# A change to a kernel

A Trainium2 kernel in raw Bass. Each change is traced through the code before it is run; then its result is given, and at the end why.

## The inputs

From the reference program:

~~~python
D_MODEL = 2048
BATCH = 1
SEQ = 256
DEPTH = 2
HEAD_DIM = 128
N_HEADS = D_MODEL // HEAD_DIM
A_Q_HEADS = N_HEADS // 2
A_KV_HEADS = A_Q_HEADS // 4
A_HALF_WINDOW = 128
B_HEADS = N_HEADS - A_Q_HEADS
B_CONFIGS = ((128, 1), (512, 4), (2048, 16))
C_HEADS = N_HEADS
GRID_W = 64
NA_KH = 8
NA_KW = 16
RMS_EPS = 1e-5
NEG = -1e30
A_Q_COLS = A_Q_HEADS * HEAD_DIM
A_KV_COLS = A_KV_HEADS * HEAD_DIM
B_COLS = B_HEADS * HEAD_DIM
AB_WIDTH = A_Q_COLS + B_COLS
AB_SPLITS = (A_Q_COLS,
             A_Q_COLS + A_KV_COLS,
             A_Q_COLS + 2 * A_KV_COLS,
             A_Q_COLS + 2 * A_KV_COLS + B_COLS,
             A_Q_COLS + 2 * A_KV_COLS + 2 * B_COLS,
             A_Q_COLS + 2 * A_KV_COLS + 3 * B_COLS)
AB_IN_COLS = A_Q_COLS + 2 * A_KV_COLS + 3 * B_COLS + AB_WIDTH
C_WIDTH = C_HEADS * HEAD_DIM
C_IN_COLS = 4 * C_WIDTH
DEPTH_2 = 1
POOL_WINDOWS = (2, 4, 8, 16)
POOL_GROUPS = 4
POOL_GROUP_DIM = D_MODEL // 16
GDN_HEAD_DIM = 128
GDN_CONV = 4
def setup_inputs(seed=0):
    out = dict(first_inputs(seed))
    for name, value in second_inputs(seed + 1).items():
        if name != "x":
            out[name + "_2"] = value
    return out
def setup_inputs(seed=0):
    import zlib
    import numpy as np
    out = dict(_drawn_inputs(seed))
    spreads = {}
    factors = {'ln_ab': 7.675,
     'sink_a': 4.877,
     'ln_c': 8.0,
     'rpb_c': 4.262,
     'norm1_w_2': 3.823,
     'pool_b_2': 64.0,
     'gdn_norm_w_2': 23.605,
     'lru_conv_b_2': 10.573,
     'lru_ba_2': 200.0,
     'lru_bx_2': 198.16,
     'norm2_w_2': 12.386,
     'final_norm_w_2': 22.687,
     'pool_scale_2': 7.782}
    for name, (base, spread) in spreads.items():
        noise = np.random.default_rng([zlib.crc32(name.encode()), seed]).standard_normal(out[name].shape)
        drawn = base * np.exp(spread * noise) if base else spread * noise
        out[name] = __import__('jax').numpy.asarray(drawn.astype(out[name].dtype))
    for name, factor in factors.items():
        out[name] = (out[name] * factor).astype(out[name].dtype)
    return out
~~~

## The kernel

This version passes the check below. Parts that the changes do not touch are left out, as marked.

~~~python
from contextlib import ExitStack
import concourse.bass as bass
from concourse import mybir
F32, FR = mybir.dt.float32, mybir.dt.float32r
ALU, ACT, AX_X = mybir.AluOpType, mybir.ActivationFunctionType, mybir.AxisListType.X
P = 128
S = 256
D = 2048
NT = S // P
NK = D // P
PANEL = 512
QK = 4
# ... lines 13 to 68 left out
def program(nc, a):
    ctx = ExitStack()
    with ctx:
# ... lines 72 to 82 left out
        ident = sb("ident", [P, P])
# ... lines 84 to 97 left out
        acc = ctx.enter_context(nc.psum_tensor("acc", [P, 2, 2 * PANEL], F32))
        aux = ctx.enter_context(nc.psum_tensor("aux", [P, 4, PANEL], F32))
# ... lines 100 to 144 left out
        x_back_mm, x_back, x_even = sem("x_back_mm"), sem("x_back"), sem("x_even")
# ... lines 146 to 150 left out
            sem(n) for n in ("gw_high", "gw_low", "gates_out", "gates_turned"))
        ff_conv, ff_gelu, ff_scaled, ff_val, ff_split, final_landed = (
            sem(n) for n in ("ff_conv", "ff_gelu", "ff_scaled", "ff_val", "ff_split", "final_landed"))
        T = lambda b: work[:, 2 * b:2 * b + 2, :]
        E = lambda b: work[:, 4 + 2 * b:6 + 2 * b, :]
        PT = lambda b: work[:, 8 + 2 * b:10 + 2 * b, :]
        AB_K = lambda n: 16 + n // 4 if n < 8 else n + 12 if n < 12 else n + 16
        AB_V = lambda n: 18 + n // 4 if n < 8 else n + 16 if n < 12 else n + 20
        key_tile = lambda layer, n: n + 16 if layer else AB_K(n)
        value_tile = lambda layer, n: n + 32 if layer else AB_V(n)
        needs = lambda layer, n: AT_C + 3 * (n // 4) + 3 if layer else AB_NEEDS[n // 4]
        Vn = lambda b: work[:, 20 + b, :].rearrange("p (k d) -> p k d", k=NT)
        bias = lambda b: work[:, 22 + 2 * b:24 + 2 * b, :]
        cmask = work[:, 26:28, :]
        flat_work, flat_aux = work[:].rearrange("p a s -> p (a s)"), aux[:].rearrange("p a s -> p (a s)")
        def windows(flat, tile):
            at, skip = (tile * S, 0) if tile == 0 else (tile * S - 192, 192)
            return flat[:, at:at + 2 * (S + KEYS_AT)].rearrange("p (t s) -> p t s", t=NT)[:, :, skip:skip + KEYS]
        window = lambda t: slice(t * KEYS_AT, t * KEYS_AT + KEYS)
        keys_of = lambda layer, t: window(t) if layer else slice(0, S)
        by_column = lambda v: v.rearrange("p (r c) -> p c r", r=GRID_H)
        in_columns = lambda v: v.rearrange("p (c r) -> p c r", r=GRID_H)
        from_columns = lambda v: v.rearrange("p a (c r) -> p a r c", r=GRID_H)
        in_rows = lambda v: v.rearrange("p a (r c) -> p a r c", r=GRID_H)
        ss, var, std, rstd = small[:, 0:2], small[:, 2:4], small[:, 4:6], small[:, 6:8]
        parts = gates[:, 156:164].rearrange("p (t i) -> p t i", t=NT)
        parts_f = gates[:, 164:172].rearrange("p (t i) -> p t i", t=NT)
        ss_f, two_var, two_std, two_rstd = small[:, 20:22], small[:, 8:12], small[:, 12:16], small[:, 16:20]
        mx = lambda b: small[:, 8 + 8 * b:10 + 8 * b]
        nm = lambda b: small[:, 10 + 8 * b:12 + 8 * b]
        rs = lambda b: small[:, 12 + 8 * b:14 + 8 * b]
        es = lambda b: small[:, 14 + 8 * b:16 + 8 * b]
        den = lambda b: small[:, 24 + 4 * b:26 + 4 * b]
        rden = lambda b: small[:, 26 + 4 * b:28 + 4 * b]
        xt = proj[:, 48:64, :]
        lnf = proj[:, 48:56, :].rearrange("p a s -> p (a s)")
        final_gain = work[:, 16:24, :].rearrange("p a s -> p (a s)")
        by_token = lambda v: v.rearrange("p (t a) s -> p t (a s)", t=NT)
        x_f = by_token(proj[:, 0:16, :])
        late = lambda m: ff_x[:, 4 * m:4 * m + 4, :, :].rearrange("p k a s -> p k (a s)")
        LAST = slice((N_OUT - 1) * PANEL, N_OUT * PANEL)
        LEFT, PIECES = slice(0, 768), (slice(768, 1408), slice(1408, D))
        scaled_tokens = lambda n: token_scale[:].unsqueeze(1).broadcast_to([P, n, S])
        wide = lambda v: v.rearrange("p k n -> p (k n)").rearrange("p (k n) -> p k n", n=S)
        flipped = lambda p, by_token: sum(p > v for v in by_token) % 2
        ahead = lambda p, by_token: sum(p > v for v in by_token)
        by_head = lambda bank, t: acc[:, bank, t * PANEL:(t + 1) * PANEL].rearrange("p (a d) -> p a d", a=4)
        turned_v = lambda layer, n: layer == 0 and n == 0
        token_v = lambda layer, n: proj[:, value_tile(layer, n), :].rearrange("p (k d) -> p k d", k=NT)
        halves = lambda h: acc[:, h, :].rearrange("p (j a s) -> p j a s", j=2, a=2)
        tiles = lambda first, n: proj[:, first:first + n, :]
        blocks = lambda first, n: proj[:, first:first + n // 2, :].rearrange("p a (b s) -> p (a b) s", b=2)
        wblocks = lambda first, n: work[:, first:first + n // 2, :].rearrange("p a (b s) -> p (a b) s", b=2)
        consts = wblocks(20, 16)
        const = lambda i: consts[:, i, :]
        lru_w = wblocks(6, 12)
        counts = work[:, 12:16, :]
        pool_a, pool_b = work[:, 16:20, :], work[:, 0:3, :]
        gate_w = small[:, 64:256]
        flat_proj = proj[:].rearrange("p a s -> p (a s)")
        first_gain = flat_proj[:, 48 * S - NK:48 * S]
        gw_hi, gw_lo = ff_hi[:, 0, 0:192], ff_hi[:, 1, 0:192]
        gates_t = work[0:12, 5, :]
        inv_norm = lambda x: small[:, 8 + 8 * x:16 + 8 * x]
        eps = small[:, 62:63]
        by_head_tile = lambda v: v.rearrange("p (h t) -> p t h", t=NT)
        inv_q, inv_k = small[:, 8:20], by_head_tile(small[:, 20:32])
        go_norm, inv_q2 = small[:, 64:76], small[:, 76:88]
        decay_rows = lambda h: wblocks(26 + h % 2, 2)
        a_log, dt_bias, exp_a_log, c_neg, c_pos = (small[:, 32 + 6 * i:38 + 6 * i] for i in range(5))
        by_tile = lambda v: v.rearrange("p (t h) -> p t h", t=NT)
        g_x, g_u, g_w, g_eq, g_q, g_rc = (gates[:, 18 * i:18 * i + 18] for i in range(6))
        g_log, g_beta, g_cum, g_ncum = (by_tile(gates[:, 108 + 12 * i:120 + 12 * i]) for i in range(4))
        g_rest, g_nbeta = gates[:, 18:24], by_tile(gates[:, 36:48])
        g_beta1, g_beta2 = by_tile(gates[:, 54:66]), by_tile(gates[:, 66:78])
        bV = blocks(SPARE0, 12)
        gB, gX, gXT = blocks(Q0, 12), blocks(K0, 12), blocks(V0, 12)
        gU = blocks(CONV0 + 12, 12)
        gBm, gW1 = blocks(CONV0, 12), blocks(GR0, 12)
        gram = lambda h: wblocks(2 * h, 4)
        u_bank, carry_bank = acc[:, 1, :], aux[:, 0:2, :].rearrange("p b n -> p (b n)")
        norm_bank = lambda j: aux[:, 3, :] if j == 2 else acc[:, 1, j * PANEL:(j + 1) * PANEL]
        acc_bank = lambda i: acc[:, i // 2, (i % 2) * PANEL:(i % 2 + 1) * PANEL]
        half_bank = lambda g: (aux[:, 3, :] if g == 2 else acc_bank(2 + g)).rearrange("p (a b) -> p a b", a=4)
        upper, lower = slice(0, P // 2), slice(P // 2, P)
        blocks_of = lambda v, r: v.rearrange("p m (n a b) -> p m n a b", a=2, b=2 << r)
        even = lambda v, r: blocks_of(v, r)[:, :, :, 0, :]
        odd = lambda v, r: blocks_of(v, r)[:, :, :, 1, :]
        packed = lambda v, r: v.rearrange("p m (n b) -> p m n b", b=2 << r)
        x_bank = lambda g: acc_bank(0) if g == 0 else aux[:, 3, :]
        v_bank = lambda g: acc_bank((1, 0, 2)[g])
        def row_of(vector, n):
            return bass.AP(tensor=vector.tensor, offset=0, ap=[[0, P], [1, n]])
        block = ctx.enter_context(nc.Block())
        def paired(eng, n, body, straight=1):
            for i in range(straight):
                body(i, i % 2)
            pairs = (n - straight) // 2
            if pairs:
                with eng.Fori(0, pairs) as r:
                    body(2 * r + straight, straight % 2)
                    body(2 * r + (straight + 1), straight % 2 ^ 1)
            if n % 2 == 0:
                body(n - 1, 1)
        @block.sync
        def _(sp):
            def load(gp, dst, src, chunks=range(4)):
                for c in chunks:
                    sp.wait_ge(lo_ready, 4 * gp - 3 + c)
                    sp.dma_start(dst(c), src(c)).then_inc(raw_landed[c], 16)
            def up_piece(w, col):
                return lambda c: w[c % 2 * (D // 2):(c % 2 + 1) * (D // 2), bass.ds(col + c // 2 * S, S)
                                   ].rearrange("(k p) n -> p k n", p=P)
            def load_up(gp, w, col):
                load(gp, lambda c: wide(raw[:, c]), up_piece(w, col))
            def load_down(gp, w, col, row0=0, chunks=range(4)):
                load(gp, lambda c: raw[:, c], lambda c: w[bass.ds(row0 + c * 512, 512), bass.ds(col, PANEL)
                                                         ].rearrange("(k p) n -> p k n", p=P), chunks)
            def outs(w, gp0):
                with sp.Fori(0, N_OUT) as q:
                    load_down(q + gp0, w, q * PANEL)
            x_rows = a["x"].rearrange("(t p) d -> p t d", p=P)
            def load_x(i):
                cols = slice(i * PANEL, (i + 1) * PANEL)
                sp.dma_start(resid[:, :, cols], x_rows[:, :, cols]).then_inc(x_landed[i], 16)
            def load_middle():
                for out, src in (
                        (work[:, 20:26, :], a["mid_consts"]),
                        (consts[:, M_POOLW:M_POOLW + POOL_G, :], a["pool_w_2"].rearrange("g c d -> c g d")),
                        (lru_w[:, 0:LRU_B, :], a["lru_wa_2"].rearrange("g c d -> c g d")),
                        (lru_w[:, LRU_B:2 * LRU_B, :], a["lru_wx_2"].rearrange("g c d -> c g d")),
                        (counts, a["counts"])):
                    sp.dma_start(out, src).then_inc(mid_landed, 16)
            def load_small():
                for out, src in (
                        (gate_w.rearrange("p (k n) -> p k n", k=NK),
                         a["w_in_2"][:, IN2_GATES:IN2_GATES + 12].rearrange("(k p) n -> p k n", p=P)),
                        (a_log, row_of(a["gdn_a_log_2"], GDN_H)),
                        (dt_bias, row_of(a["gdn_dt_bias_2"], GDN_H))):
                    sp.dma_start(out, src).then_inc(mid_landed, 16)
            def load_first(c, k0, n, landed):
                row = c * 512 + k0 * P
                sp.dma_start(raw[:, c, k0:k0 + n, :],
                             a["w_in_ab"][row:row + n * P, AB_PANELS[0][0]:AB_PANELS[0][0] + PANEL
                                          ].rearrange("(k p) n -> p k n", p=P)).then_inc(landed, 16)
            def load_xt(i):
                sp.dma_start(xt[:, 4 * i:4 * i + 4, :],
                             a["xt"][i * PANEL:(i + 1) * PANEL, :].rearrange("(k p) s -> p k s", p=P)
                             ).then_inc(xt_landed[i], 16)
            for k in range(QK):
                load_first(0, k, 1, piece_landed[k] if k < QK - 1 else raw_landed[0])
            for i in range(1, 3):
                load_xt(i)
                load_first(i, 0, 2, piece_landed[i + 2])
                load_first(i, 2, 2, raw_landed[i])
            load_xt(3)
            load_first(3, 0, QK, raw_landed[3])
            sp.dma_start(ident[:], a["ident"]).then_inc(ident_landed, 16)
            first_up = lambda chunks: load(1, lambda c: wide(raw[:, c]), up_piece(a["w_in_ab"], AB_PANELS[1][0]), chunks)
            first_up((0,))
            load_x(0)
            load_x(1)
            first_up((1,))
            load_x(2)
            load_x(3)
            for i in range(3):
                rows = a[f"rows{i}"]
# ... lines 318 to 366 left out
        def _(act):
# ... lines 368 to 593 left out
            def middle():
                f = nc.scalar.activation
                bank4 = lambda v: v.rearrange("p (a b) -> p a b", a=4)
# ... lines 597 to 602 left out
                def turned_inverse(g):
                    act.wait_ge(x_turned, g + 1)
                    copy(gXT[:, 4 * g:4 * g + 4, :], bank4(x_bank(g))).then_inc(x_copied, 1)
# ... lines 606 to 612 left out
                def first_product(r, g):
                    act.wait_ge(w1_ready, 3 * r + g + 1)
                    copy(gW1[:, 4 * g:4 * g + 4, :], bank4(aux[:, g, :])).then_inc(w1_out, 1)
                def packed_product(r, g):
                    act.wait_ge(w1_ready, 3 * r + g + 1)
                    copy(gW1[upper, 4 * g:4 * g + 4, upper], bank4(aux[upper, g, 0:2 * P])).then_inc(w1_out, 1)
                def even_columns(r, g):
                    act.wait_ge(x_next, 3 * r + g - 2)
                    copy(packed(gBm[:, 4 * g:4 * g + 4, lower], r), even(gXT[:, 4 * g:4 * g + 4, :], r)).then_inc(x_even, 1)
# ... lines 622 to 639 left out
                for g in range(3):
                    act.wait_ge(w1_ready, 3 * 5 + g + 1)
                    copy(gW1[upper, 4 * g:4 * g + 4, lower], bank4(aux[:, g, :])[upper, :, lower]).then_inc(w1_out, 1)
# ... lines 643 to 788 left out
        def _(dve):
# ... lines 790 to 850 left out
            def diagonal(k, scale):
                if k > 0:
                    dve.wait_ge(scale_mm, k)
                tt(scale_diag[:], ident[:].unsqueeze(1).broadcast_to([P, NT, P]),
# ... lines 855 to 964 left out
            def low(layer, j):
                dve.wait_ge(y_hi, 4 * layer + j + 1)
                four = slice(4 * j, 4 * j + 4)
                out, y, hi = ff_lo[:, four, :], proj[:, four, :], ff_hi[:, four, :].bitcast(F32)
# ... lines 969 to 1090 left out
                            ins = stt(gB[:, 2 * h + t, :], cum(t), -1.0, const(M_NAT), ALU.mult, ALU.add)
                    ins.then_inc(decay_arg, 1)
                if 6 <= p < 9 and c == 1:
                    if p == 6:
                        dve.wait_ge(pool_mm, 1)
                    else:
                        dve.wait_ge(decay_cum, p - 6)
                    for h in (2 * (p - 6), 2 * (p - 6) + 1):
                        for t in range(NT):
                            ins = ts(decay_rows(h)[:, t, :], const(M_LE), g_log[:, t, h:h + 1], None, ALU.mult)
                    ins.then_inc(decay_in, 1)
                if 6 <= p < 9 and c == 3:
                    x = p - 6
                    dve.wait_ge(ss_ready, x + 1)
                    ts(inv_norm(x), aux[:, 1, 8 * x:8 * x + 8], 1e-6, None, ALU.add).then_inc(ss_eps, 1)
                if p >= 7 and c == 1:
                    x = p - 7
                    dve.wait_ge(ss_root, x + 1)
                    chain.link(nc.vector.reciprocal(inv_norm(x), inv_norm(x)))
                    if x == 1:
                        chain.link(ts(inv_q, inv_q, SCALE, None, ALU.mult))
                        chain.link(tt(inv_q2, inv_q, inv_q, ALU.mult))
                        chain.link(ts(inv_q2, inv_q2, 1.0 / P, None, ALU.mult))
                    if x == 2:
                        chain.link(tt(g_beta1, g_beta, inv_k, ALU.mult))
                        chain.link(tt(g_beta2, g_beta1, inv_k, ALU.mult))
                        ts(g_nbeta, g_beta2, -1.0, None, ALU.mult).then_inc(beta_ready, 1)
                if 20 <= at < 38 and at != 23:
                    conv_qkv(at - 20)
                if at == 22:
                    conv_qkv(3)
            def middle():
                four = lambda v, g: v[:, 4 * g:4 * g + 4, :]
                bank4 = lambda v: v.rearrange("p (a b) -> p a b", a=4)
                def masked_gram(h):
                    dve.wait_ge(gram_ready, h + 1)
                    dots = aux[:, 2 + h % 2, :].rearrange("p (a b) -> p a b", a=4)
                    chain.link(tt(gram(h)[:, 3, :], dots[:, 3, :], gram(h)[:, 1, :], ALU.mult))
                    tt(gram(h)[:, 0:3, :], dots[:, 0:3, :], gram(h)[:, 0:3, :], ALU.mult)
                    for t in range(NT):
                        ins = stt(gB[:, 2 * h + t, :], aux[:, h % 2, S + t * P:S + (t + 1) * P],
                                  g_beta2[:, t, h:h + 1], gB[:, 2 * h + t, :], ALU.mult, ALU.mult)
                    ins.then_inc(gram_masked, 1)
                def mask(g, level, done):
                    tt(four(gBm, g), four(gB, g), const(level).unsqueeze(1).broadcast_to([P, 4, P]), ALU.mult
                       ).then_inc(done, 1)
                def first_inverse(g):
                    dve.wait_ge(level_first, g + 1)
                    tt(four(gX, g), ident[:].unsqueeze(1).broadcast_to([P, 4, P]), four(gBm, g), ALU.subtract
                       ).then_inc(x_init, 1)
                dve.wait_ge(decay_exp, 3)
                for h in range(4):
                    masked_gram(h)
                first_inverse(0)
                masked_gram(4)
                masked_gram(5)
                first_inverse(1)
                dve.wait_ge(gram_masked, GDN_H)
                mask(2, M_LEVEL, level_first)
                dve.wait_ge(x_init, 2)
                mask(1, M_LEVEL + 1, by_vector)
                first_inverse(2)
                dve.wait_ge(x_init, 3)
                mask(2, M_LEVEL + 1, by_vector)
                dve.wait_ge(w_used, 4 * AT_OUT2)
                to_tile(4 * IN2_PANELS[N_IN2 - 1], 1, LOW_IN2 + N_IN2 - 1)
                split(AT_OUT2, 1)
                def better(r, last=False, amid=None):
                    for g in range(3):
                        dve.wait_ge(z_ready_inv, 3 * r + g + 1)
                        if r == 0:
                            tt(four(gXT, g), four(gXT, g), bank4(aux[:, g, :]), ALU.subtract).then_inc(x_next, 1)
                        else:
                            cols = odd(four(gXT, g), r)
                            tt(cols, cols, packed(bank4(aux[:, g, :])[:, :, upper], r), ALU.subtract).then_inc(x_next, 1)
                    if amid:
                        amid()
                    for g in range(3):
                        dve.wait_ge(x_back_mm, 3 * r + g + 1)
                        if last:
                            nc.vector.tensor_copy(gX[upper, 4 * g:4 * g + 4, upper], half_bank(g)[upper, :, upper]
                                                  ).then_inc(x_back, 1)
                        else:
                            nc.vector.tensor_copy(four(gX, g)[upper], bank4(acc_bank(g))[upper]).then_inc(x_back, 1)
                def low_of(y, first, n):
                    tt(act_lo[:, first:first + n, :], y, act_hi[:, first:first + n, :].bitcast(F32), ALU.subtract
                       ).then_inc(mid_split, 1)
                dve.wait_ge(mid_hi, 1)
                better(0, amid=lambda: low_of(tiles(U0, POOL_G), 0, POOL_G))
                better(1, amid=lambda: low_of(tiles(XR0, LRU_B), POOL_G + GDN_H, LRU_B))
                for r in range(2, 4):
                    better(r)
                better(4, last=True)
                for g in range(3):
                    dve.wait_ge(z_ready_inv, 3 * 5 + g + 1)
                    corner = gXT[upper, 4 * g:4 * g + 4, lower]
                    tt(corner, corner, bank4(aux[:, g, :])[upper, :, lower], ALU.subtract).then_inc(x_next, 1)
                heads = lambda v, t: v[:, t * GDN_H:(t + 1) * GDN_H, :]
                six = lambda v: v[:, 0:GDN_H * P].rearrange("p (a b) -> p a b", a=GDN_H)
                dve.wait_ge(u_mm, 1)
                nc.vector.tensor_copy(heads(gU, 0), six(u_bank)).then_inc(u_out, 1)
                dve.wait_ge(carry_mm, 1)
                for h in range(GDN_H):
                    ins = stt(bV[:, 2 * h + 1, :], six(carry_bank)[:, h, :], g_nbeta[:, 1, h:h + 1], bV[:, 2 * h + 1, :],
                              ALU.mult, ALU.add)
                ins.then_inc(rhs_ready, 1)
                dve.wait_ge(u_mm, 2)
                nc.vector.tensor_copy(heads(gU, 1), six(u_bank)).then_inc(u_out, 1)
                split(AT_OUT2, 2)
                y = lambda j: tiles(K0 + 2 * j, 2)
                for j in range(3):
                    dve.wait_ge(go_sq, j + 1)
                    ins = nc.vector.tensor_reduce(go_norm[:, 4 * j:4 * j + 4], bank4(tiles(SQ0 + 2 * j, 2).rearrange(
                        "p a s -> p (a s)")), AX_X, ALU.add)
                chain.link(ins)
                tt(go_norm, go_norm, inv_q2, ALU.mult).then_inc(go_eps, 1)
                dve.wait_ge(go_root, 1)
                chain.link(nc.vector.reciprocal(go_norm, go_norm))
                chain.link(tt(go_norm, go_norm, inv_q, ALU.mult))
                for j in range(3):
                    tt(four(gW1, j), bank4(aux[:, j, :]),
                       go_norm[:, 4 * j:4 * j + 4].unsqueeze(2).broadcast_to([P, 4, P]), ALU.mult).then_inc(go_scaled, 1)
                def low_part(j):
                    dve.wait_ge(mid_hi, j + 2)
                    hi = act_hi[:, POOL_G + 2 * j:POOL_G + 2 * j + 2, :].bitcast(F32)
                    tt(act_lo[:, POOL_G + 2 * j:POOL_G + 2 * j + 2, :], y(j), hi, ALU.subtract).then_inc(gdn_split, 1)
                dve.wait_ge(silu_done, 6)
                for j in range(3):
                    dve.wait_ge(go_turned, j + 1)
                    stt(y(j), norm_bank(j).rearrange("p (a s) -> p a s", a=2), params[:, PR_GN:PR_GN + 1],
                        tiles(Z0 + 2 * j, 2), ALU.mult, ALU.mult).then_inc(go_y, 1)
                    if j > 0:
                        low_part(j - 1)
                low_part(2)
            def ffn():
                def gate_out(n, i, h):
                    out = work[:, bass.ds(4 * i + 2 * h, 2), :]
                    dve.wait_ge(low_copied, 2 * n + (h + 1))
                    tt(out, halves(h)[:, :, 0, :], out, ALU.add).then_inc(summed, 1)
                    dve.wait_ge(summed, 2 * n + (h + 1))
                    tt(out, out, scaled_tokens(2), ALU.mult).then_inc(evacuated, 1)
                def conv_gate(gp, g, base, i):
                    dve.wait_ge(evacuated, 2 * (gp + i) + 2)
                    chain.n = base + 8 * g + 2 * i
                    conv_rows([ff_gate[:, 4 * i + j, :] for j in range(4)], [work[:, 4 * i + j, :] for j in range(4)],
                              [lambda tap, j=j: params[:, bass.ds(PR_FFN_CONV + 48 * tap + 16 * g + 4 * i + j, 1)]
                               for j in range(4)], [None] * 4, 3).then_inc(ff_conv, 1)
                def scaled_gate(g, i):
                    def between(c):
                        if c == 0:
                            dve.wait_ge(ff_gelu, 4 * g + i + 1)
                            gate = ff_gate[:, bass.ds(4 * i, 4), :]
                            tt(gate, gate, scaled_tokens(4), ALU.mult).then_inc(ff_scaled, 1)
                    return between
                def val_out(g, n, i, h):
                    if h == 0:
                        dve.wait_ge(ff_scaled, 4 * g + i + 1)
                    gate = ff_gate[:, bass.ds(4 * i + 2 * h, 2), :]
                    val = squared[:, h, :].rearrange("p (j s) -> p j s", j=2)
                    dve.wait_ge(low_copied, 2 * n + (h + 1))
                    tt(val, halves(h)[:, :, 0, :], val, ALU.add).then_inc(summed, 1)
                    dve.wait_ge(summed, 2 * n + (h + 1))
                    tt(gate, gate, val, ALU.mult).then_inc(evacuated, 1)
                base = chain.n
                def gate_panel(g, i, first=False):
                    gp = g * N_FFN + AT_FFN
                    n = 8 * g + (i + LOW_FFN)
# ... lines 1258 to 1348 left out
            def scales_by_column(c):
                if c == 2:
                    rows = token_scale[:].rearrange("p (t n) -> p t n", t=NT)
                    chain.link(tt(scale_diag[:], rows, ident[:].unsqueeze(1).broadcast_to([P, NT, P]), ALU.mult))
# ... lines 1353 to 1396 left out
        def _(pool):
# ... lines 1398 to 1425 left out
            def level(g, mask):
                return tt(gBm[:, 4 * g:4 * g + 4, :], gB[:, 4 * g:4 * g + 4, :],
# ... lines 1428 to 1435 left out
            for r in range(1, 5):
                for g in range(3):
                    pool.wait_ge(w1_ready, 3 * r + g - 2)
                    four = lambda v: v[:, 4 * g:4 * g + 4, :]
                    tt(packed(four(gBm)[:, :, upper], r), even(four(gB), r),
                       even(consts[:, M_LEVEL + 1 + r:M_LEVEL + 2 + r, :].broadcast_to([P, 4, P]), r), mul
                       ).then_inc(level_masked, 1)
            for g in range(3):
                pool.wait_ge(w1_ready, 3 * 4 + g + 1)
                tt(gBm[:, 4 * g:4 * g + 4, upper], gB[:, 4 * g:4 * g + 4, upper],
                   const(M_LEVEL + 6)[:, upper].unsqueeze(1).broadcast_to([P, 4, P // 2]), mul).then_inc(level_masked, 1)
# ... lines 1447 to 1455 left out
        def _(pe):
# ... lines 1457 to 1533 left out
            def out_part(c, part):
                gp = AT_OUT2
                x = lambda v, k, t: v[:, 4 * OUT2_ORDER[c] + k, t * P:(t + 1) * P]
                out = lambda t: acc[:, 0, t * PANEL:(t + 1) * PANEL]
                if part == 0:
                    pe.wait_ge(mid_split, c + 1)
                    pe.wait_ge(hi_ready, 4 * gp + c + 1)
                if part == 4:
                    pe.wait_ge(lo_ready, 4 * gp + c + 1)
                if part < 4:
                    for t in range(NT):
                        mm(out(t), x(act_hi, part, t), w_hi[:, c, part, :], start=(c == 0 and part == 0), stop=False)
                        mm(out(t), x(act_lo, part, t), w_hi[:, c, part, :], start=False, stop=False)
                else:
                    for k in (2 * part - 8, 2 * part - 7):
                        for t in range(NT):
                            ins = mm(out(t), x(act_hi, k, t), w_lo[:, c, k, :], start=False, stop=False)
                if part == 5:
                    ins.then_inc(w_used, 1)
# ... lines 1553 to 1590 left out
            def turn(k, i, rows):
                if i >= 2:
                    pe.wait_ge(lo_act, 4 * k + i - 1)
                for j in range(4):
                    for t in range(NT):
                        ins = nc.tensor.transpose(aux[:, 2 * (i % 2) + j // 2, (j % 2) * S + t * P:(j % 2) * S + (t + 1) * P],
                                                  rows[:, t, (4 * i + j) * P:(4 * i + j + 1) * P], ident[:])
# ... lines 1598 to 1617 left out
            def turn_params():
# ... lines 1619 to 1621 left out
                for i in range(3):
                    n = a[f"rows{i}"].shape[0]
                    nc.tensor.transpose(aux[:, 2, at:at + n], work[0:n, i, 0:P], ident[0:n, 0:n]
# ... lines 1625 to 1641 left out
            def turn_v_and_scores(layer, n, b):
# ... lines 1643 to 1646 left out
                if turned_v(layer, n):
                    for at in range(2 * NT):
                        v = proj[:, AB_V(4 * (at // NT)), :]
                        ins = nc.tensor.transpose(aux[:, 2, at * P:(at + 1) * P],
                                                  v[:, at % NT * P:(at % NT + 1) * P], ident[:])
# ... lines 1652 to 1659 left out
            def turn_probs(layer, n, b):
# ... lines 1661 to 1664 left out
                for t in range(NT):
                    for k in range(NT):
                        ins = nc.tensor.transpose(aux[:, 3, k * S + t * P:k * S + (t + 1) * P],
                                                  E(b)[:, t, k * P:(k + 1) * P], ident[:])
# ... lines 1669 to 1728 left out
            def mixers(p, c):
# ... lines 1730 to 1737 left out
                if (p, c) == (1, 0):
                    pe.wait_ge(gates_out, 1)
                    for t in range(NT):
                        ins = nc.tensor.transpose(aux[:, 0, S + 12 * t:S + 12 * t + 12],
                                                  gates_t[:, t * P:(t + 1) * P], ident[0:12, 0:12])
# ... lines 1743 to 1771 left out
                        pe.wait_ge(ss_eps, x)
                    for i in range(8):
                        ins = mm(aux[:, 1, 8 * x + i:8 * x + i + 1], work[:, 12 + i // 2, (i % 2) * P:(i % 2 + 1) * P],
                                 const(M_ONES)[:, 0:1], start=True, stop=True)
                    ins.then_inc(ss_ready, 1)
                if 6 <= p < 9 and c == 3:
                    pe.wait_ge(decay_in, p - 5)
                    if p == 6:
                        pe.wait_ge(gates_ready, 1)
                    else:
                        pe.wait_ge(decay_exp, p - 6)
                    for i in range(4):
                        ins = mm(aux[:, 0, i * P:(i + 1) * P], const(M_ONES), decay_rows(i // 2)[:, i % 2, :],
                                 start=True, stop=True)
                    ins.then_inc(decay_cum, 1)
            def middle():
                pe.wait_ge(silu_done, 3)
                pe.wait_ge(decay_exp, 3)
                for h in range(GDN_H):
                    q, k = proj[:, CONV0 + h, :], proj[:, CONV0 + 6 + h, :]
                    if h >= 2:
                        pe.wait_ge(gram_masked, h - 1)
                    low, high = aux[:, h % 2, :], aux[:, 2 + h % 2, :]
                    for t in range(NT):
                        kt = k[:, t * P:(t + 1) * P]
                        mm(low[:, S + t * P:S + (t + 1) * P], kt, kt, start=True, stop=True)
                    mm(high[:, 0:S], k[:, 0:P], q, start=True, stop=True)
                    mm(high[:, S:S + P], k[:, P:S], q[:, P:S], start=True, stop=True)
                    mm(high[:, S + P:2 * S], k[:, 0:P], k[:, P:S], start=True, stop=True).then_inc(gram_ready, 1)
                def turn_inverse(g):
                    pe.wait_ge(x_init, g + 1)
                    for i in range(4):
                        ins = nc.tensor.transpose(x_bank(g)[:, i * P:(i + 1) * P], gX[:, 4 * g + i, :], ident[:])
                    ins.then_inc(x_turned, 1)
                def turn_values(g):
                    for m in range(4 * g, 4 * g + 4):
                        ins = nc.tensor.transpose(v_bank(g)[:, (m % 4) * P:(m % 4 + 1) * P],
                                                  proj[:, CONV0 + 12 + m // 2, (m % 2) * P:(m % 2 + 1) * P], ident[:])
                    ins.then_inc(gv_turned, 1)
                def first_product(g):
                    for i in range(4):
                        ins = mm(aux[:, g, i * P:(i + 1) * P], gBm[:, 4 * g + i, :], gXT[:, 4 * g + i, :],
                                 start=True, stop=True)
                    ins.then_inc(w1_ready, 1)
                pe.wait_ge(evacuated, 2 * AT_OUT2 - 1)
                turn_inverse(0)
                pe.wait_ge(silu_done, 4)
                turn_values(0)
                pe.wait_ge(x_copied, 1)
                pe.wait_ge(level_masked, 1)
                pe.wait_ge(gram_masked, GDN_H)
                first_product(0)
                turn_inverse(1)
                turn_values(1)
                pe.wait_ge(x_copied, 2)
                turn_inverse(2)
                pe.wait_ge(by_vector, 1)
                first_product(1)
                pe.wait_ge(x_copied, 3)
                pe.wait_ge(by_vector, 2)
                first_product(2)
                pe.wait_ge(silu_done, 5)
                pe.wait_ge(evacuated, 2 * AT_OUT2)
                turn_values(2)
                def first_better():
                    for g in range(3):
                        pe.wait_ge(w1_out, g + 1)
                        for i in range(4):
                            m = 4 * g + i
                            ins = mm(aux[:, g, i * P:(i + 1) * P], gX[:, m, :], gW1[:, m, :], start=True, stop=True)
                        ins.then_inc(z_ready_inv, 1)
                def better(r):
                    for g in range(3):
                        pe.wait_ge(level_masked, 3 * r + g - 1)
                        pe.wait_ge(x_next, 3 * r + g - 2)
                        for i in range(4):
                            m = 4 * g + i
                            ins = mm(aux[upper, g, i * P // 2:(i + 1) * P // 2], gBm[:, m, upper],
                                     odd(gXT[:, m:m + 1, :], r)[:, 0], start=True, stop=True)
                        ins.then_inc(w1_ready, 1)
                    for g in range(3):
                        pe.wait_ge(x_even, 3 * r + g - 2)
# ... lines 1854 to 1859 stand in the diff
                        for i in range(4):
                            m = 4 * g + i
                            ins = mm(aux[:, g, i * P:i * P + P // 2], gX[upper, m, :], gW1[upper, m, upper],
                                     start=True, stop=True)
                        ins.then_inc(z_ready_inv, 1)
                def last_better():
                    for g in range(3):
                        pe.wait_ge(level_masked, 3 * 5 + g - 1)
                        pe.wait_ge(x_next, 3 * 5 + g - 2)
                        for i in range(4):
                            m = 4 * g + i
                            ins = mm(aux[upper, g, i * P + P // 2:(i + 1) * P], gBm[:, m, upper], gXT[:, m, lower],
                                     start=True, stop=True)
                        ins.then_inc(w1_ready, 1)
                        for i in range(4):
                            ins = nc.tensor.transpose(half_bank(g)[upper, i, upper], gXT[upper, 4 * g + i, upper],
                                                      ident[upper, upper])
                        ins.then_inc(x_back_mm, 1)
                    for g in range(3):
                        pe.wait_ge(w1_out, 3 * 5 + g + 1)
                        pe.wait_ge(x_back, 3 * 5 + g - 2)
                        for i in range(4):
                            m = 4 * g + i
                            ins = mm(aux[upper, g, i * P + P // 2:(i + 1) * P], gX[upper, m, upper], gW1[upper, m, lower],
                                     start=True, stop=True)
                        ins.then_inc(z_ready_inv, 1)
                first_better()
                pe.wait_ge(gv_ready, 3)
# ... lines 1888 to 1895 stand in the diff
                ins.then_inc(u_mm, 1)
                out_part(0, 2)
                pe.wait_ge(u_out, 1)
                for h in range(GDN_H):
                    ins = mm(carry_bank[:, h * P:(h + 1) * P], gram(h)[:, 3, :], gU[:, h, :], start=True, stop=True)
                ins.then_inc(carry_mm, 1)
                out_part(0, 3)
                out_part(0, 4)
                pe.wait_ge(rhs_ready, 1)
                for h in range(GDN_H):
                    ins = mm(u_bank[:, h * P:(h + 1) * P], gXT[:, 2 * h + 1, :], bV[:, 2 * h + 1, :],
                             start=True, stop=True)
                ins.then_inc(u_mm, 1)
                out_part(0, 5)
                pe.wait_ge(u_out, 2)
                for h in range(GDN_H):
                    out = lambda t: aux[:, h // 2, (h % 2) * S + t * P:(h % 2) * S + (t + 1) * P]
                    mm(out(0), gram(h)[:, 0, :], gU[:, h, :], start=True, stop=True)
                    mm(out(1), gram(h)[:, 1, :], gU[:, h, :], start=True, stop=False)
                    ins = mm(out(1), gram(h)[:, 2, :], gU[:, GDN_H + h, :], start=False, stop=True)
                    if h % 2 == 1:
                        ins.then_inc(go_ready, 1)
                for part in range(4):
                    out_part(1, part)
                for j in range(3):
                    pe.wait_ge(go_scaled, j + 1)
                    for i in range(4):
                        ins = nc.tensor.transpose(norm_bank(j)[:, i * P:(i + 1) * P], gW1[:, 4 * j + i, :], ident[:])
                    ins.then_inc(go_turned, 1)
                for part in range(4, 6):
                    out_part(1, part)
            pe.wait_ge(ones_ready, 1)
            warm_up(10)
            attention_layer(0)
            deproject(AT_OUT_AB, N_OUT, ff_hi, ff_lo, lambda c: pe.wait_ge(y_lo, c + 1),
                      between=turning(1, AT_OUT_AB))
            attention_layer(1)
            deproject(AT_OUT_C, N_OUT, ff_hi, ff_lo, lambda c: pe.wait_ge(y_lo, 4 + c + 1),
                      between=turning(2, AT_OUT_C))
            panel(AT_IN2, act_x, lambda c: mixers(0, c), **first_of(2, AT_OUT_C))
            for p in range(1, N_IN2):
                panel(AT_IN2 + p, act_x, lambda c: mixers(p, c))
            middle()
            def mixed(c):
                pe.wait_ge(gdn_split, c)
            deproject(AT_OUT2, N_OUT, act_hi, act_lo, mixed, between=turning(3, AT_OUT2), order=OUT2_ORDER, begun=2)
            for g in range(FFN_GROUPS):
                gp = g * N_FFN + AT_FFN
                if g == 0:
                    panel(gp, ff_x, **first_of(3, AT_OUT2))
                else:
                    panel(gp, ff_x, after_out=True)
                for i in range(1, 8):
                    panel(gp + i, ff_x)
                deproject(gp + 8, 4 if g < FFN_GROUPS - 1 else 3, act_hi, act_lo,
                          lambda c: pe.wait_ge(ff_split, 4 * g + c + 1))
            last_panel(AT_FFN + FFN_GROUPS * N_FFN - 1)
def shape_constants():
    import numpy as np
    t = np.arange(S)
    dist = np.abs(t[:, None] - t[None, :]).astype(np.float32)
    slopes = np.exp2(-8.0 * np.arange(1, HEADS + 1, dtype=np.float32) / HEADS).astype(np.float32)
    band = np.where(dist <= 128, 0.0, NEG)
    count = sum(((t[:, None] - t[None, :]) % d == 0) & (dist <= w // 2) for w, d in ((128, 1), (512, 4), (2048, 16)))
    held = np.where(count > 0, np.log(np.maximum(count, 1)), NEG)
    bias = np.stack([-slopes[h] * dist + (band if h < A_HEADS else held) for h in range(HEADS)])
    bias = bias.reshape(HEADS, NT, P, S).transpose(0, 2, 1, 3)
    col = np.arange(GRID_W)
    start = np.clip(col - 8, 0, GRID_W - 16)
    inside = (col[None, :] >= start[:, None]) & (col[None, :] < start[:, None] + 16)
    by_column = np.repeat(np.repeat(np.where(inside, 0.0, NEG), GRID_H, 0), GRID_H, 1)
    cmask = by_column.reshape(NT, P, S).transpose(1, 0, 2)
    q = np.arange(P)
    level = [(q[:, None] // (2 * b) == q[None, :] // (2 * b)) & (q[:, None] % (2 * b) >= b) & (q[None, :] % (2 * b) < b)
             for b in (1, 2, 4, 8, 16, 32, 64)]
    nat = np.where(q[None, :] <= q[:, None], 0.0, NEG)
    mid = [*level, nat, nat.T, q[:, None] <= q[None, :], q[:, None] > q[None, :], np.ones((P, P))]
    counts = np.stack([1.0 / np.minimum(t + 1, w) for w in (2, 4, 8, 16)])
    return {
        "ident": np.eye(P, dtype=np.float32),
# ... lines 1976 to 2016 left out
~~~

## The check

Each version is built for the chip and then run in the instruction-level simulator with its race detector on. The run must end, and the outputs must be finite and agree with the reference within bounds. A version can fail by a data race, a semaphore race, a deadlock, NaN or inf, wrong values, a read of memory that it has not written, or a refusal by the build. The simulator fills memory that was never written with NaN and refuses most reads of bytes that still belong to an earlier tile. The race detector takes semaphore waits and drains, with what follows from them, as order. Queue order serves between TensorE's matmuls and transposes, except in the row-tile case below; on another engine it does not order a compute instruction's write after an earlier compute instruction's read, whatever the distance. It also counts as data races, when nothing orders them, two engines on one PSUM bank and 32-partition quadrant, reads included; two matmuls from different row tiles of one tiling mode into one bank and quadrant; and two Pool instructions in which different Q7 cores both read or both write the same 16 partitions, the cores being counted from each operand's start partition. A wait on an engine's compute instruction covers its earlier compute instructions. Most reads of SBUF or PSUM bytes last written under another tensor's name are refused, padding included.

## Change 1, to the kernel above

~~~diff
--- before.py
+++ after.py
@@ -1854,6 +1854,8 @@
                         for i in range(4):
                             ins = nc.tensor.transpose(acc_bank(g)[upper, i * P:(i + 1) * P], gBm[:, 4 * g + i, lower], ident[:])
                         ins.then_inc(x_back_mm, 1)
+                    if r in (2, 4):
+                        out_part(0, r // 2 - 1)
                     for g in range(3):
                         pe.wait_ge(w1_out, 3 * r + g + 1)
                         pe.wait_ge(x_back, 3 * r + g - 2)
@@ -1888,8 +1890,6 @@
                 for r in range(1, 5):
                     better(r)
                 last_better()
-                out_part(0, 0)
-                out_part(0, 1)
                 pe.wait_ge(x_next, 3 * 6)
                 for h in range(GDN_H):
                     ins = mm(u_bank[:, h * P:(h + 1) * P], gXT[:, 2 * h, :], bV[:, 2 * h, :], start=True, stop=True)
~~~

### Trace

1. Hunk 1 inserts, in PE `better(r)`, `out_part(0, r // 2 - 1)` for r = 2 (part 0) and r = 4 (part 1), after the three transposes that raise `x_back_mm` and before the loop that waits on `w1_out` and `x_back`. It touches `acc[:, 0, :]`, `act_hi`, `act_lo`, `w_hi`, `mid_split` and `hi_ready`. Hunk 2 removes `out_part(0, 0)` and `out_part(0, 1)` after `last_better()`. Parts 2 to 5 stay where they were.

2. Which banks does part 0 write? `out = lambda t: acc[:, 0, t * PANEL:(t + 1) * PANEL]` covers 512 fp32 columns for t = 0 and t = 1, which is two full 2 KiB banks on all 128 partitions. `acc_bank(i)` is `acc[:, i // 2, (i % 2) * PANEL:...]`, so `acc_bank(0)` is out(0), `acc_bank(1)` is out(1), and `acc_bank(2)` is the first half of `acc[:, 1]`.

3. Who else uses those banks at that point? The context of hunk 1 has `nc.tensor.transpose(acc_bank(g)[upper, i * P:(i + 1) * P], gBm[...], ident[:])` for g = 0, 1, 2, so `acc_bank(0)` and `acc_bank(1)` hold transposes on partitions 0 to 63. DVE reads them with `nc.vector.tensor_copy(four(gX, g)[upper], bank4(acc_bank(g))[upper]).then_inc(x_back, 1)`.

4. Pairing of trips: `first_better` raises no `x_back_mm`. PE r = 1 raises it to 1..3, which DVE `better(0)` awaits; PE r = 2 raises it to 4..6, for DVE `better(1)`, which waits `3 * 1 + g + 1` = 4, 5, 6 and raises `x_back` to 4, 5, 6. PE r = 4 raises 10..12 for DVE `better(3)`. `last_better` raises 13..15 for `better(4, last=True)`, which reads `half_bank(g)`: `acc_bank(2)`, `acc_bank(3)` and `aux[:, 3]`. The old place of part 0 therefore came when `acc[:, 0]` was no longer read.

5. Does anything hold part 0 until DVE has copied at r = 2? PE's next wait on that copy is `pe.wait_ge(x_back, 3 * r + g - 2)`, values 4, 5, 6, and it now comes after the inserted call. Before it, PE has waited at r = 1 only for `x_back` 1..3. At r = 2 the waits on `x_next` and `x_even` concern the copies and subtractions of `gXT`; in DVE's `better(1)` all three `x_next` increments, 4 to 6, precede the `x_back` copies.

6. Do the waits inside `out_part` close it? `pe.wait_ge(mid_split, 1)` is met by `low_of` in the `amid` of DVE `better(0)`, before even that trip's copies. `pe.wait_ge(hi_ready, 4 * gp + 1)` concerns the high part of weight chunk 0, whose producer is in omitted lines; no printed line makes it follow `x_back` 4. So nothing printed orders the matmul's write of `acc_bank(0)` after DVE's read of partitions 0 to 63.

7. The same at g = 1: DVE's copy of `acc_bank(1)`, raising `x_back` to 5, stands against out(1) of part 0. The Trainium skill's PSUM page says that a TensorE write and a VectorE read in one bank and quadrant at once are a collision, which hardware neither arbitrates nor stalls. Quadrants 0 and 1 are shared here.

8. At r = 4, part 1 has `start=False`. For `part` 1 there is no wait at all, and DVE `better(3)` reads `acc_bank(0)` and `acc_bank(1)` for `x_back` 10 and 11. PE waits for these only afterwards: a second instance of the same race.

9. Is the accumulation kept between r = 2 and r = 4? PE r = 3 transposes `gBm` into `acc_bank(0)[upper]` and `acc_bank(1)[upper]` across all 512 columns, and r = 4 does so again. Partial sums on partitions 0 to 63 from part 0 are overwritten. Even with order supplied, `acc[:, 0]` would end wrong.

10. Could it hang first? `mid_split` 1 needs only `z_ready_inv` 1..3 from `first_better`, already issued. The moved block removes no wait that `u_mm` relies on: `pe.wait_ge(x_next, 3 * 6)` remains. `act_hi` and `act_lo` for chunk 0 are guarded by the same `mid_split` wait. No cycle shows in the printed lines.

11. Ranking: the unordered PE write against the DVE read at r = 2 is met first and does not depend on the values. The wrong accumulation of step 9 follows behind it. The forecast is a data race on the PSUM banks of `acc[:, 0]`.

Verdict before the run: it fails with a data race (chance of passing: 3 in 100).

### Result

The version failed with a data race.

~~~text
PsumBankConflict: PSUM bank conflict (core 0): DVE READ(acc) and the earlier PE WRITE(acc) both use PSUM bank 0, partitions 0-31, and nothing orders them: the earlier instruction is PE instruction #6152 and engine DVE is only synchronized with PE instructions through #6142.
Prior Instruction I-12946 :  PE Matmult out=[dt.float32@acc_set:[[2048, 128], [1, 512]]] in=[dt.float32r@w_hi_set:[[4096, 128], [1, 512]], dt.float32r@act_x_set+256:[[8192, 128], [1, 128]]] start_tensor_calc=False stop_tensor_calc=False tile_size=(128, 128) tile_position=(0, 0) 
Current Instruction I-4567 : DVE TensorCopy wait:S[x_back_mm]>=4 out=[dt.float32@proj_set+2560:[[16384, 64], [1, 512]]] in=[dt.float32@acc_set:[[2048, 64], [1, 512]]]  update:S[x_back]++1
~~~

## Trying a fix

Steps 5 and 6 found it: bank 0 is `acc_bank(0)`, PE #6152 is the inserted matmul, and the DVE copy waiting on `x_back_mm` 4 knows PE only through #6142. Moving the transposes to `half_bank(g)` also removes step 9's overwriting, which a wait alone would not.

~~~diff
--- before.py
+++ after.py
@@ -1172,5 +1172,5 @@
                                                   ).then_inc(x_back, 1)
                         else:
-                            nc.vector.tensor_copy(four(gX, g)[upper], bank4(acc_bank(g))[upper]).then_inc(x_back, 1)
+                            nc.vector.tensor_copy(four(gX, g)[upper], half_bank(g)[upper]).then_inc(x_back, 1)
                 def low_of(y, first, n):
                     tt(act_lo[:, first:first + n, :], y, act_hi[:, first:first + n, :].bitcast(F32), ALU.subtract
@@ -1853,5 +1853,5 @@
                         pe.wait_ge(x_even, 3 * r + g - 2)
                         for i in range(4):
-                            ins = nc.tensor.transpose(acc_bank(g)[upper, i * P:(i + 1) * P], gBm[:, 4 * g + i, lower], ident[:])
+                            ins = nc.tensor.transpose(half_bank(g)[upper, i, :], gBm[:, 4 * g + i, lower], ident[:])
                         ins.then_inc(x_back_mm, 1)
                     if r in (2, 4):
~~~

`acc[:, 0]` then holds only the sums. The three new banks are free before r = 1: PE has waited for `evacuated`, `gram_masked`, `x_copied` 3 and `gv_ready` 3. Each reuse, `last_better` included, follows the previous trip's `x_back` waits, and all counts stay. The remaining risk is a left-out access to `acc_bank(3)` or `aux[:, 3]`, or a left-out later use of `acc[:, 0]`; neither looks likely. Chance of passing: 90 in 100.

The patched version passed the check.

The run confirms that nothing in the left-out lines conflicts with the new banks, and that the sums in `acc[:, 0]` survive the transposes of r = 3 and r = 4; the patched version was not run on a chip. The patch cures the fault by separating the banks. It adds no wait and keeps both moved parts in place. The two hunks were not run apart.

## Why change 1 failed

The rule is the one of the Trainium skill's PSUM page: TensorE writing and VectorE reading one bank and quadrant at once raises `PSUM_COLLISION`, and the reader mostly gets wrong data. Before the change, `out_part(0, 0)` came after `last_better()`, past PE's waits for every DVE copy out of `acc[:, 0]`. A run on a chip can therefore return wrong data when the two overlap; the failing version was not run there.

The trace in hindsight. The forecast was right, and step 5 decided it. The message also settles step 6's doubt over the unseen producer of `hi_ready`: the write came before the read in the run, so that wait does not hold the write behind the read. One phrase in step 10 is false: `mid_split` 1 does not need "only" `z_ready_inv` 1..3, since `dve.wait_ge(mid_hi, 1)` also stands before `better(0)`; the step's conclusion holds, because PE's `x_next` waits at r = 2 already come after that `low_of`. The pair at g = 1, the r = 4 instance and step 9's overwritten sums were not reached by the failing run. The patched version has none of them, since its transposes through `half_bank` leave `acc[:, 0]` alone.

To carry over. When a matmul group is moved earlier into a loop, list every other writer and reader of its PSUM banks from its first matmul to its last, and check that something orders the moved write after each read of the banks' earlier contents, that no `start=True` matmul and no transpose into the same bank and quadrant, in whatever columns, falls between its first matmul and its last, and that no other write to the group's elements falls between its first matmul and the read of its sums.
